# A change to a kernel

A Trainium2 kernel in raw Bass. Each change is traced through the code before it is run; then its result is given, and at the end why.

## The inputs

From the reference program:

~~~python
D_MODEL = 1024
BATCH = 1
SEQ = 256
DEPTH = 2
CHUNK = 64
Q_BLOCK = 128
ROPE_THETA = 500000.0
NORM_EPS = 1e-6
NEG_INF = -1e30
N_EVEN = (DEPTH + 1) // 2
N_ODD = DEPTH // 2
H_A = 8
Q_LORA = 256
KV_LORA = 128
NOPE_A = 64
ROPE_A = 32
V_A = 64
H_B = 8
DH_B = 64
ROT_B = DH_B // 4
H_IDX = 8
D_IDX = 32
ROT_IDX = D_IDX // 4
TOPK_MAX = 256
EVEN_SPLIT_SIZES = (Q_LORA, KV_LORA, ROPE_A, H_B * DH_B, H_B * DH_B, H_B * DH_B, H_IDX * D_IDX, D_IDX, H_IDX)
IN_EVEN = sum(EVEN_SPLIT_SIZES)
MIX_EVEN = H_A * V_A + H_B * DH_B
H_C = 8
DH_C = 64
ROT_C = DH_C // 4
IN_ODD = 3 * H_C * 2 * DH_C
MIX_ODD = H_C * 2 * DH_C
D_FF = 2816
N_EXP = 8
TOP_E = 2
D_FF_E = 3584
kernel_name = 'hybrid_mla_dsa_diffattn_moe_streaming'
_drawn_inputs = setup_inputs
def setup_inputs(seed: int = 0) -> dict:
    key = jax.random.key(seed)
    keys = jax.random.split(key, 32)
    kl = [keys[i] for i in range(32)]
    f32 = jnp.float32
    def w(i, shape, fan_in):
        return jax.random.normal(kl[i], shape, f32) * fan_in ** -0.5
    def gain(i, shape):
        return 1.0 + 0.02 * jax.random.normal(kl[i], shape, f32)
    E, O = N_EVEN, N_ODD
    return {
        'x': jax.random.normal(kl[0], (BATCH, SEQ, D_MODEL), f32),
        'ev_norm_mix': gain(1, (E, D_MODEL)),
        'ev_w_in': w(2, (E, D_MODEL, IN_EVEN), D_MODEL),
        'ev_g_q_lat': gain(3, (E, Q_LORA)),
        'ev_w_uq': w(4, (E, Q_LORA, H_A * (NOPE_A + ROPE_A)), Q_LORA),
        'ev_g_kv_lat': gain(5, (E, KV_LORA)),
        'ev_w_ukv': w(6, (E, KV_LORA, H_A * (NOPE_A + V_A)), KV_LORA),
        'ev_g_idx_k': gain(7, (E, D_IDX)),
        'ev_w_out': w(8, (E, MIX_EVEN, D_MODEL), MIX_EVEN),
        'ev_norm_ffn': gain(9, (E, D_MODEL)),
        'ev_w_gate': w(10, (E, D_MODEL, D_FF), D_MODEL),
        'ev_w_up': w(11, (E, D_MODEL, D_FF), D_MODEL),
        'ev_w_down': w(12, (E, D_FF, D_MODEL), D_FF),
        'od_norm_mix': gain(13, (O, D_MODEL)),
        'od_w_qkv': w(14, (O, D_MODEL, IN_ODD), D_MODEL),
        'od_lambda_q1': 0.1 * jax.random.normal(kl[15], (O, DH_C), f32),
        'od_lambda_k1': 0.1 * jax.random.normal(kl[16], (O, DH_C), f32),
        'od_lambda_q2': 0.1 * jax.random.normal(kl[17], (O, DH_C), f32),
        'od_lambda_k2': 0.1 * jax.random.normal(kl[18], (O, DH_C), f32),
        'od_g_sub': gain(19, (O, 2 * DH_C)),
        'od_w_out': w(20, (O, MIX_ODD, D_MODEL), MIX_ODD),
        'od_norm_ffn': gain(21, (O, D_MODEL)),
        'od_w_router': w(22, (O, D_MODEL, N_EXP), D_MODEL),
        'od_w_gate_e': w(23, (O, N_EXP, D_MODEL, D_FF_E), D_MODEL),
        'od_w_up_e': w(24, (O, N_EXP, D_MODEL, D_FF_E), D_MODEL),
        'od_w_down_e': w(25, (O, N_EXP, D_FF_E, D_MODEL), D_FF_E),
        'final_norm': gain(26, (D_MODEL,)),
    }
def setup_inputs(seed=0):
    import zlib
    import numpy as np
    out = dict(_drawn_inputs(seed))
    spreads = {}
    factors = {'ev_g_q_lat': 3.838,
     'od_norm_mix': 2.691,
     'final_norm': 22.131,
     'od_lambda_k1': 3.233,
     'od_lambda_k2': 5.143,
     'od_g_sub': 3.308,
     'od_norm_ffn': 3.071}
    for name, (base, spread) in spreads.items():
        noise = np.random.default_rng([zlib.crc32(name.encode()), seed]).standard_normal(out[name].shape)
        drawn = base * np.exp(spread * noise) if base else spread * noise
        out[name] = __import__('jax').numpy.asarray(drawn.astype(out[name].dtype))
    for name, factor in factors.items():
        out[name] = (out[name] * factor).astype(out[name].dtype)
    return out
~~~

## The kernel

This version passes the check below. Parts that the changes do not touch are left out, as marked.

~~~python
import math
from contextlib import ExitStack
import concourse.bass as bass
from concourse import mybir
ALU = mybir.AluOpType
ACT = mybir.ActivationFunctionType
AX = mybir.AxisListType
F32 = mybir.dt.float32
F32R = mybir.dt.float32r
I32 = mybir.dt.int32
U32 = mybir.dt.uint32
P = 128
S, D = 256, 1024
T = S // P
KC = D // P
# ... lines 16 to 19 left out
H = 8
NOPE, ROPE_A, V_A = 64, 32, 64
DH = 64
Q_LORA, KV_LORA = 256, 128
D_IDX = 32
D_FF, D_FF_E, N_EXP = 2816, 3584, 8
IN_EVEN = 2248
C_Q, C_KV, K_ROPE, Q_B, K_B, V_B, Q_I, K_I, W_I = 0, 256, 384, 416, 928, 1440, 1952, 2208, 2240
# ... lines 28 to 32 left out
RAW, HL = 7, 3
TW = 2048
T_UQ, T_UKV, T_OUT0 = 4, 6, 12
IN_TILES = [(0, 1), (2, 3), (5, 7), (8, 9), (10, 11)]
T_FFN = 16
FFN_STEPS = 6
T_QKV = T_FFN + 33
T_OUT1 = T_QKV + 12
# ... lines 41 to 48 left out
LAST = N_EXP - 1
# ... lines 50 to 53 left out
COEF, RECIP_1, HEAD_MS, LAM, NEG_LAM, LAST_MS = 16, 32, 64, 80, 84, 88
G_MIX0, G_QL, G_KV, G_FFN0, G_MIX1, G_SUB, G_FFN1, N_GAINS = 0, 8, 10, 11, 19, 27, 28, 36
K_ID, K_IOTA, K_TRI, K_HID, K_E, N_CONST = 0, 128, 256, 384, 768, 776
# ... lines 57 to 75 left out
def trunk(nc, a):
    x_in, consts_in, rope_in, out = a["x"], a["consts"], a["rope"], a["out"]
    with ExitStack() as ctx:
        base = 16512
        limit = 229368
        def at(name, offset, shape, dt=F32):
            return nc.alloc_sbuf_tensor_at(name, shape, dt, offset=offset).ap()
# ... lines 83 to 91 left out
        def sem(name):
            return ctx.enter_context(nc.semaphore(name))
        raw, _ = sb("raw", [P, RAW, TW])
        w_hi, _ = sb("w_hi", [P, HL, TW], F32R)
        w_lo, _ = sb("w_lo", [P, HL, TW], F32R)
        x, _ = sb("x_sb", [P, T, D])
        xt_hi, xt_at = sb("xt_hi", [P, KC, S], F32R)
        xt_lo, _ = sb("xt_lo", [P, KC, S], F32R)
        z, z_at = sb("z", [P, T, ZW])
        qa, qa_at = sb("qa", [P, T, H, NOPE + ROPE_A])
        ka, ka_at = sb("ka", [P, T, H, NOPE + ROPE_A])
        qk_t, qk_at = sb("qk_t", [P, 2, KC, S])
        idx_t, idx_at = sb("idx_t", [P, 3, S])
        sc, sc_at = sb("sc", [P, 3, 512])
        pr, pr_at = sb("pr", [P, 3, 512])
        pt, _ = sb("pt", [P, 2, 2, P])
        cst, _ = sb("cst", [P, N_CONST])
        rope, _ = sb("rope_sb", [P, T, N_ROT])
        key_mask, _ = sb("key_mask", [P, T, S])
        gains, _ = sb("gains", [P, N_GAINS])
        stat, _ = sb("stat", [P, 96])
        sums, _ = sb("sums", [P, 64])
        peak, _ = sb("peak", [P, 4, 2])
        recip, _ = sb("recip", [P, 8])
        top8, _ = sb("top8", [P, 8])
# ... lines 117 to 122 stand in the diff
        lat_hi = at("lat_hi", qk_at, [P, 3, S], F32R)
        lat_lo = at("lat_lo", qk_at + 3072, [P, 3, S], F32R)
        qb_t = at("qb_t", xt_at + 4096, [P, 4, S])
        kb_t = at("kb_t", xt_at + 12288, [P, 4, S])
        ob_hi = at("ob_hi", qk_at, [P, 4, S], F32R)
        ob_lo = at("ob_lo", qk_at + 4096, [P, 4, S], F32R)
        rope_tmp = at("rope_tmp", ka_at + 2048, [P, 2, 2 * T * H * DH // 8])
        oc_hi = at("oc_hi", qa_at, [P, 4, S], F32R)
        oc_lo = at("oc_lo", qa_at + 4096, [P, 4, S], F32R)
# ... lines 132 to 147 left out
        ident_r = at("ident_r", qa_at + 10240, [P, P], F32R)
# ... lines 149 to 162 left out
        ident = cst[:, K_ID:K_ID + P]
# ... lines 164 to 166 left out
        ones, _ = sb("ones", [P, P])
        ones_r, _ = sb("ones_r", [P, P], F32R)
        tri_r, _ = sb("tri_r", [P, P], F32R)
        iota_1, _ = sb("iota_1", [P, P])
        chose_r, _ = sb("chose_r", [P, T, 8], F32R)
        hidden = [cst[:, K_HID:K_HID + P], cst[:, K_HID + P:K_HID + P + S]]
        B = [nc.alloc_psum_tensor(f"bank{i}", [P, 512], F32).ap() for i in range(8)]
# ... lines 174 to 177 left out
        raw_landed = [sem(f"raw_landed{i}") for i in range(RAW)]
        hi_ready = sem("hi_ready")
        lo_ready = sem("lo_ready")
        tile_used = sem("tile_used")
# ... lines 182 to 196 left out
        o_filled_hi = sem("o_filled_hi")
# ... lines 198 to 207 stand in the diff
        unit_out = [sem(f"unit_out{q}") for q in range(19)]
# ... lines 209 to 214 left out
        ix_dots = sem("ix_dots")
        ix_relu = sem("ix_relu")
        ix_sum = sem("ix_sum")
# ... lines 218 to 220 left out
        mixed = sem("mixed")
# ... lines 222 to 224 left out
        o_out = sem("o_out")
# ... lines 226 to 235 left out
        wr_split = sem("wr_split")
# ... lines 237 to 312 left out
        PRE = pre_tiles()
        size_of = [c * w for c, w, _ in PRE]
        def turn_idx(g):
            return (idx_t[:, 0:2, :].rearrange("p c t -> p (c t)"), P, 512) if g == 0 else (idx_t[:, 2, :], P, S)
        def turn_a(g):
            return qk_t[0:NOPE + ROPE_A, g // 4, 2 * (g % 4):2 * (g % 4) + 2, :].rearrange("p c t -> p (c t)"), NOPE + ROPE_A, 512
        def turn_b(g):
            return (qb_t, kb_t)[g // 2][:, 2 * (g % 2):2 * (g % 2) + 2, :].rearrange("p c t -> p (c t)"), P, 512
        def turn_c(half, qk, pair):
            h = 4 * half + 2 * pair
            return qk_t[:, qk, h:h + 2, :].rearrange("p c t -> p (c t)"), P, 512
        block = ctx.enter_context(nc.Block())
        @block.sync
        def _(sp):
            sp.dma_start(x[:, :, :], x_in[0].rearrange("(b p) d -> p b d", p=P)).then_inc(x_landed, 16)
            for i, (chunks, width, src) in enumerate(PRE):
                if i >= RAW:
                    sp.wait_ge(lo_ready, i - RAW + 1)
                sp.dma_start(slot(raw, i % RAW, chunks, width), src).then_inc(raw_landed[i % RAW], 16)
# ... lines 332 to 368 left out
        def _(act):
            act.dma_start(cst[:, :], consts_in).then_inc(cst_landed, 16)
            act.dma_start(gain_rows[G_MIX0:G_MIX0 + 8, :], a["ev_norm_mix"][0].rearrange("(c p) -> c p", p=P)).then_inc(mix_landed, 16)
            def hi_part(i, size=None):
                size = size_of[i] if size is None else size
                act.wait_ge(raw_landed[i % RAW], 16 * (i // RAW + 1))
# ... lines 375 to 380 stand in the diff
                act.wait_ge(tile_used, j * JOB + g - HL + 1)
                act.activation(w_hi[:, g % HL, :], raw[:, g % RAW, :], ACT.Copy).then_inc(hi_ready, 1)
# ... lines 383 to 390 left out
            def root(c0, n):
                counts["var"] += 1
                act.wait_ge(var_ready, counts["var"])
                act.activation(stat[:, c0:c0 + n], stat[:, c0:c0 + n], ACT.Sqrt).then_inc(root_ready, 1)
# ... lines 395 to 413 left out
            def in_unit(q):
                c0, c1 = IN_COLS[q]
                act.wait_ge(tile_used, IN_TILES[q][1] + 1)
                act.activation(z[:, 0, c0:c1], B[2 * (q % 2)][:, 0:c1 - c0], ACT.Copy, scale=stat[:, 0:1]).then_inc(unit_out[q], 1)
# ... lines 418 to 424 left out
            def fill_o(layer, half, b):
                dst = (xt_hi, ob_hi, oc_hi, ob_hi)[2 * layer + half]
                act.wait_ge(o_t, 4 * layer + 2 * half + b + 1)
                act.activation(dst[:, 0:4, b * P:b * P + P], B[o_bank(half, b)].rearrange("p (c t) -> p c t", c=4), ACT.Copy,
                               scale=gains[:, G_SUB:G_SUB + 1] if layer else 1.0).then_inc(o_filled_hi, 1)
# ... lines 430 to 468 left out
            for q in range(2):
                src = B[4 + 2 * q].rearrange("p (h d) -> p h d", h=4)
# ... lines 471 to 475 left out
            def turn(first, n, dst):
                for g in range(n):
                    if (first + g) % 2 == 0:
                        act.wait_ge(turn_t, first + g + 1)
                        d, parts, width = dst(g)
                        act.activation(d, B[turn_bank(first + g)][0:parts, 0:width], ACT.Copy).then_inc(turn_s, 1)
            turn(0, 2, turn_idx)
            hi_part(9)
# ... lines 484 to 497 stand in the diff
                        nk = P * (i // H % 2 + 1)
# ... lines 499 to 501 left out
                        act.activation(pr[:, i % 3, 0:nk], sc[:, i % 3, 0:nk], ACT.Exp, bias=peak[:, i % 3, 0:1], scale=-1.0,
                                       accum_out=sums[:, i:i + 1]).then_inc(exps, 1)
                    if i >= 2:
                        v = i - 2
                        nk = P * (v // H % 2 + 1)
# ... lines 507 to 509 left out
                        act.activation(pt[:, v % 2].rearrange("p k q -> p (k q)")[:, 0:nk], B[6][:, 0:nk], ACT.Copy)\
# ... lines 511 to 536 stand in the diff
                    u = 4 * H + n
                    if i < H:
                        nk = P * (i // 4 + 1)
# ... lines 540 to 546 left out
                    if i >= 2:
                        v = u - 2
                        nk = P * ((i - 2) // 4 + 1)
                        act.wait_ge(probs_t, v + 1)
                        act.wait_ge(pv, v - 1)
# ... lines 552 to 566 stand in the diff
            fill_o(0, 1, 0)
            hi_part(T_FFN)
# ... lines 569 to 574 left out
            act.activation(ones_r, ones, ACT.Copy).then_inc(wr_split, 1)
# ... lines 576 to 621 left out
            turn(16, 2, lambda g: turn_c(0, 1, g))
            hi_part(T_QKV + 7)
# ... lines 624 to 667 stand in the diff
            fill_block(0, lambda c: G_FFN1 + c)
# ... lines 669 to 756 left out
        def _(pool):
# ... lines 758 to 793 left out
            def rotate_unit(k):
                c0 = QKV_COLS[k]
                pool.wait_ge(unit_out[11 + k], 2)
# ... lines 797 to 813 stand in the diff
                .then_inc(late_landed, 16)
            pool.dma_start(gain_row, a["od_norm_ffn"].to_broadcast([P, D])).then_inc(gain_row_landed, 16)
# ... lines 816 to 828 left out
        def _(dve):
            steps = [0]
            def link(ins):
                steps[0] += 1
                ins.then_inc(v_step, 1)
                dve.wait_ge(v_step, steps[0])
            def lo_part(i):
                size = size_of[i]
# ... lines 837 to 842 stand in the diff
                dve.tensor_tensor(w_lo[:, g % HL, :], raw[:, g % RAW, :], w_hi[:, g % HL, :].bitcast(F32), ALU.subtract)\
                   .then_inc(lo_ready, 1)
            counts = {"squares": 0, "root": 0, "chunks": 0, "inverse": 0}
            def inverse_root(c0, n, squared, scale=1.0):
                counts["squares"] += squared
                dve.wait_ge(squares, counts["squares"])
                dve.tensor_scalar(stat[:, c0:c0 + n], stat[:, c0:c0 + n], scale, EPS, ALU.mult, ALU.add).then_inc(var_ready, 1)
                counts["root"] += 1
                dve.wait_ge(root_ready, counts["root"])
# ... lines 852 to 868 left out
            def in_unit(q):
                c0, c1 = IN_COLS[q]
                dve.wait_ge(tile_used, IN_TILES[q][1] + 1)
                dve.tensor_scalar(z[:, 1, c0:c1], B[2 * (q % 2) + 1][:, 0:c1 - c0], stat[:, 1:2], None, ALU.mult)\
                   .then_inc(unit_out[q], 1)
# ... lines 874 to 881 left out
            def fill_o(layer, half, b):
                hi, dst = ((xt_hi, xt_lo), (ob_hi, ob_lo), (oc_hi, oc_lo), (ob_hi, ob_lo))[2 * layer + half]
                hi, dst = hi[:, 0:4, b * P:b * P + P].bitcast(F32), dst[:, 0:4, b * P:b * P + P]
                src = B[o_bank(half, b)].rearrange("p (c t) -> p c t", c=4)
                dve.wait_ge(o_filled_hi, 4 * layer + 2 * half + b + 1)
                if layer:
                    dve.scalar_tensor_tensor(dst, src, gains[:, G_SUB:G_SUB + 1], hi, ALU.mult, ALU.subtract).then_inc(o_filled_lo, 1)
                else:
                    dve.tensor_tensor(dst, src, hi, ALU.subtract).then_inc(o_filled_lo, 1)
# ... lines 891 to 912 left out
            def turn(first, n, dst):
                for g in range(n):
                    if (first + g) % 2:
                        dve.wait_ge(turn_t, first + g + 1)
                        d, parts, width = dst(g)
                        dve.tensor_copy(d, B[turn_bank(first + g)][0:parts, 0:width]).then_inc(turn_v, 1)
# ... lines 919 to 963 left out
            dve.wait_ge(tile_used, T_UKV + 1)
            for q in range(2):
                src = B[5 + 2 * q].rearrange("p (h d) -> p h d", h=4)
                dve.tensor_scalar(ka[:, 1, 4 * q:4 * q + 4, 0:NOPE], src[:, :, 0:NOPE], stat[:, 11:12], None, ALU.mult)\
                   .then_inc(unit_out[7 + q], 1)
                dve.tensor_scalar(z[:, 1, V_MLA + 256 * q:V_MLA + 256 * q + 256].rearrange("p (h d) -> p h d", h=4),
                                  src[:, :, NOPE:], stat[:, 11:12], None, ALU.mult).then_inc(unit_out[7 + q], 1)
            lo_part(8)
            turn(0, 2, turn_idx)
# ... lines 973 to 980 stand in the diff
                for s in range(2):
# ... lines 982 to 992 stand in the diff
                link(dve.max(top8[:, :], work))
                link(dve.match_replace(work, top8[:, :], work, TAKEN))
                if i % H == TOP_K // 8 - 1:
                    link(dve.tensor_scalar(work, work, TAKEN / 2, NEG, ALU.is_gt, ALU.mult))
            def leave_even(g):
                dst = o_a[:, g] if g < 2 else z[:, g - 2, Q_B:K_B]
                link(dve.reciprocal(recip[:, 0:8], sums[:, H * g:H * g + H]))
                dve.tensor_tensor(dst.rearrange("p (h d) -> p h d", h=H), B[7][:, :].rearrange("p (h d) -> p h d", h=H),
                                  recip[:, 0:8].unsqueeze(2).to_broadcast([P, H, DH]), ALU.mult).then_inc(o_out, 1)
            def attend_even(beside):
                for i in range(4 * H + 3):
                    if i < 4 * H:
                        b, nk = i // H % 2, P * (i // H % 2 + 1)
# ... lines 1006 to 1013 left out
                    if i >= 3 and (i - 3) % H == H - 1:
# ... lines 1015 to 1048 stand in the diff
            add_out(0, 0)
            fill_block(0, lambda c: G_FFN0 + c)
            add_out(0, 1)
# ... lines 1052 to 1055 left out
            def add_down(n, tiles):
                for half in range(2):
                    dve.wait_ge(tile_used, T_FFN + tiles[min(half, len(tiles) - 1)] + 1)
                    for b in range(T):
# ... lines 1060 to 1062 left out
                        part = x[:, b, 512 * half:512 * half + 512]
# ... lines 1064 to 1128 left out
            def attend_odd(half, beside):
                for i in range(H + 3):
                    n = H * half + i
                    u = 4 * H + n
                    if i < H:
                        b, nk = i // 4, P * (i // 4 + 1)
                        dve.wait_ge(scores, u + 1)
                        dve.wait_ge(exps, u - 2)
                        for c in range(2):
                            t = dve.tensor_tensor_reduce(sc[:, u % 3, c * S:c * S + nk], B[4 + c][:, 0:nk], hidden[b],
                                                         -DH ** -0.5, 3e38, ALU.add, ALU.min, peak[:, u % 3, c:c + 1])
# ... lines 1140 to 1160 stand in the diff
                dve.reciprocal(mean, mean).then_inc(inv_ready, 1)
                counts["inverse"] += 1
                dve.wait_ge(inv_ready, counts["inverse"])
                for g in range(g0, g0 + n):
                    o = z[:, g % 2, 512 * (g // 2):512 * (g // 2) + 512].rearrange("p (h d) -> p h d", h=4)
                    dve.scalar_tensor_tensor(o, o, 1.0 - LAMBDA_INIT,
                                             stat[:, HEAD_MS + 4 * g:HEAD_MS + 4 * g + 4].unsqueeze(2).to_broadcast([P, 4, 2 * DH]),
                                             ALU.mult, ALU.mult).then_inc(o_normed, 1)
# ... lines 1169 to 1185 stand in the diff
            lo_part(T_OUT1)
            dve.wait_ge(rows_cleared, 16 * (COLS + 1))
# ... lines 1188 to 1202 stand in the diff
            head_norm(3, 1)
            lo_part(T_OUT1 + 3)
            fill_o(1, 1, 1)
            dve.tensor_scalar(iota_1, iota, 1.0, None, ALU.add).then_inc(iota_ready, 1)
            dve.wait_ge(wr_split, 4)
            dve.tensor_tensor(wr_lo[:, :, :], wr[:, :, :], wr_hi[:, :, :].bitcast(F32), ALU.subtract).then_inc(wr_split_lo, 1)
# ... lines 1209 to 1399 left out
        def _(pe):
# ... lines 1401 to 1434 left out
            def in_half(q, half):
                tile, (c0, c1) = IN_TILES[q][half], IN_COLS[q]
                width = c1 - c0
                pe.wait_ge(hi_ready, tile + 1)
                for b in range(T):
                    for c in range(4):
                        kc = 4 * half + c
# ... lines 1442 to 1455 stand in the diff
                pe.wait_ge(o_filled_lo, 4 * layer + 2 * half + b + 1)
                pe.wait_ge(hi_ready, tile + 1)
# ... lines 1458 to 1464 stand in the diff
                if b == 1:
                    m.then_inc(tile_used, 1)
                elif half == 1:
                    m.then_inc(out_done, 1)
                yield
# ... lines 1470 to 1475 stand in the diff
                        pe.wait_ge(hi_ready, tile + k + 1)
# ... lines 1477 to 1481 left out
                        pe.wait_ge(lo_ready, tile + k + 1)
# ... lines 1483 to 1490 left out
            def qkv_half(k, half):
                tile = T_QKV + 2 * k + half
                pe.wait_ge(hi_ready, tile + 1)
                for b in range(T):
                    for c in range(4):
# ... lines 1496 to 1509 stand in the diff
            pe.wait_ge(gains_ready, 1)
# ... lines 1511 to 1515 left out
            pe.transpose(B[7][:, 0:N_GAINS], gain_rows[:, :], ident[0:N_GAINS, 0:N_GAINS]).then_inc(gains_t, 1)
# ... lines 1517 to 1543 left out
            def turn(first, n, source, parts=P):
                for g in range(n):
                    G = first + g
                    if 4 <= G < 10:
                        pe.wait_ge(turn_v if G % 2 else turn_s, (G - 4) // 2 + 1)
                    elif G in (12, 13, 20, 21):
                        pe.wait_ge(turn_v if G % 2 else turn_s, (G - 2) // 2 + 1)
                    for k, ap in enumerate(source(g)):
                        m = pe.transpose(B[turn_bank(G)][0:parts, k * P:k * P + P], ap, ident)
                    m.then_inc(turn_t, 1)
            def heads_a(g):
                src = (qa, ka)[g // 4]
                return [src[:, b, h, :] for h in (2 * (g % 4), 2 * (g % 4) + 1) for b in range(T)]
# ... lines 1557 to 1562 stand in the diff
            pe.wait_ge(rot_ready, 1)
            for q in (7, 8):
# ... lines 1565 to 1590 stand in the diff
                for i in range(4 * H + 3):
                    if i < 4 * H:
                        b, h, nk = i // H % 2, i % H, P * (i // H % 2 + 1)
# ... lines 1594 to 1625 left out
            def fill_o(layer, half, b):
                pe.wait_ge(o_normed if layer else o_out, 2 * half + b + 1)
                if layer:
                    o = z[:, b, 512 * half:512 * half + 512]
                else:
                    o = o_a[:, b, :] if half == 0 else z[:, b, Q_B:K_B]
                for c in range(4):
                    m = pe.transpose(B[o_bank(half, b)][:, c * P:c * P + P], o[:, c * P:c * P + P], ident)
                m.then_inc(o_t, 1)
            def out0_first():
                for b in range(T):
                    for q in range(2):
# ... lines 1638 to 1652 stand in the diff
                    fill_o(0, 0, 1)
# ... lines 1654 to 1660 stand in the diff
            all_of(out_half(0, 1, 0, 0))
            fill_o(0, 1, 1)
# ... lines 1663 to 1753 left out
            def attend_odd(half, beside):
                for i in range(H + 3):
# ... lines 1756 to 1771 left out
                    if i >= 3:
                        v, b, h = u - 3, (i - 3) // 4, 4 * half + (i - 3) % 4
                        pe.wait_ge(probs_out, v + 1)
                        if (i - 3) % 4 == 0:
                            pe.wait_ge(o_out, 4 + 2 * half + b)
                        for k in range(b + 1):
                            m = pe.matmul(B[7][:, 2 * DH * (h % 4):2 * DH * (h % 4) + 2 * DH], pt[:, v % 2, k, :],
                                          z[:, k, 2 * D + 2 * DH * h:2 * D + 2 * DH * h + 2 * DH], start=(k == 0), stop=(k == b))
# ... lines 1780 to 1809 stand in the diff
                for b in range(T):
                    for q in range(2):
                        yield from out_half(1, 0, b, q)
# ... lines 1813 to 1831 stand in the diff
            all_of(out_half(1, 1, 0, 1))
# ... lines 1833 to 1995 left out
~~~

## The check

Each version is built for the chip and then run in the instruction-level simulator with its race detector on. The run must end, and the outputs must be finite and agree with the reference within bounds. A version can fail by a data race, a semaphore race, a deadlock, NaN or inf, wrong values, a read of memory that it has not written, or a refusal by the build. The simulator fills memory that was never written with NaN and refuses most reads of bytes that still belong to an earlier tile. The race detector takes semaphore waits and drains, with what follows from them, as order. Queue order serves between TensorE's matmuls and transposes, except in the row-tile case below; on another engine it does not order a compute instruction's write after an earlier compute instruction's read, whatever the distance. It also counts as data races, when nothing orders them, two engines on one PSUM bank and 32-partition quadrant, reads included; two matmuls from different row tiles of one tiling mode into one bank and quadrant; and two Pool instructions in which different Q7 cores both read or both write the same 16 partitions, the cores being counted from each operand's start partition. A wait on an engine's compute instruction covers its earlier compute instructions. Most reads of SBUF or PSUM bytes last written under another tensor's name are refused, padding included.

## Change 1, to the kernel above

~~~diff
--- before.py
+++ after.py
@@ -117,6 +117,7 @@
         over, _ = sb("over", [P, 5], I32)
         rows, _ = sb("rows", [P, 4 * T], U32)
         slot_rows = nc.dram_tensor("slot_rows", [SLOTS, D], F32, kind="Internal").ap()
+        ix_b1 = [at("ix_b1_0", ka_at, [P, 512]), at("ix_b1_1", ka_at + 4096, [P, 512])]
         xn = at("xn", z_at + 16384, [P, T, D])
         sg = at("sg", z_at, [P, T, 512])
         hh = at("hh", z_at + 4096, [P, T, 512])
@@ -198,10 +199,7 @@
         o_filled_lo = sem("o_filled_lo")
         out_done = sem("out_done")
         last_down = sem("last_down")
-        coef_ready = sem("coef_ready")
         o_normed = sem("o_normed")
-        weighed = sem("weighed")
-        o_squares = sem("o_squares")
         x_added = sem("x_added")
         p_step = sem("p_step")
         qk_roped = sem("qk_roped")
@@ -375,6 +373,23 @@
                 if i >= HL:
                     act.wait_ge(tile_used, i - HL + 1)
                 act.activation(w_hi[:, i % HL, 0:size], raw[:, i % RAW, 0:size], ACT.Copy).then_inc(hi_ready, 1)
+            def hi_piece(i, c):
+                n = size_of[i] // 4
+                if c == 0:
+                    act.wait_ge(raw_landed[i % RAW], 16 * (i // RAW + 1))
+                    act.wait_ge(tile_used, i - HL + 1)
+                part = act.activation(w_hi[:, i % HL, n * c:n * c + n], raw[:, i % RAW, n * c:n * c + n], ACT.Copy)
+                if c == 3:
+                    part.then_inc(hi_ready, 1)
+            def hi_pieces(i, plan):
+                for tile, first in plan:
+                    if first <= i < first + 4:
+                        hi_piece(tile, i - first)
+            def hi_halves(i, plan):
+                for tile, first in plan:
+                    if first <= i < first + 2:
+                        hi_piece(tile, 2 * (i - first))
+                        hi_piece(tile, 2 * (i - first) + 1)
             def job_hi(j, i):
                 g = T_MOE + i
                 act.wait_ge(raw_landed[g % RAW], j * (16 * JOB // RAW) + 16 * (g // RAW + 1))
@@ -484,14 +499,19 @@
             in_unit(2)
             turn(2, 8, turn_a)
             hi_part(10)
-            for k in range(8):
+            def dots_relu(k):
                 act.wait_ge(ix_dots, k + 1)
-                if k >= 3:
-                    act.wait_ge(ix_sum, 2 * (k - 2))
-                n = 2 * P * (k // 4 + 1)
-                act.activation(sc[:, k % 3, 0:n], B[4 + k % 4][:, 0:n], ACT.Relu, scale=(H * D_IDX) ** -0.5).then_inc(ix_relu, 1)
-                if k == 5:
-                    hi_part(11)
+                if k < 4:
+                    if k == 3:
+                        act.wait_ge(ix_sum, 2)
+                    dst, src = sc[:, k % 3, 0:2 * P], B[4 + k][:, 0:2 * P]
+                else:
+                    if k >= 6:
+                        act.wait_ge(ix_sum, 2 * (k - 1))
+                    dst, src = ix_b1[k % 2], B[k % 2]
+                act.activation(dst, src, ACT.Relu, scale=(H * D_IDX) ** -0.5).then_inc(ix_relu, 1)
+            for k in range(4):
+                dots_relu(k)
             def attend_even(beside):
                 for i in range(4 * H + 2):
                     if i < 4 * H:
@@ -511,26 +531,21 @@
                            .then_inc(probs_out, 1)
                     beside(i)
             def beside_even(i):
-                if i == 1:
+                if i < 4:
+                    dots_relu(4 + i)
+                elif i == 4:
                     in_unit(3)
-                elif i == 2:
-                    hi_part(T_OUT0)
-                elif i == 8:
-                    hi_part(T_OUT0 + 1)
+                elif i == 12:
+                    turn(10, 2, turn_b)
                 elif i == 13:
-                    in_unit(4)
-                elif i == 14:
-                    turn(10, 2, turn_b)
-                elif i == 15:
                     turn(12, 2, lambda g: turn_b(g + 2))
                 elif i == 16:
+                    in_unit(4)
+                elif i == 17:
                     fill_o(0, 0, 0)
-                elif i == 17:
-                    hi_part(T_OUT0 + 2)
                 elif i == 21:
                     fill_o(0, 0, 1)
-                elif i == 29:
-                    hi_part(T_OUT0 + 3)
+                hi_pieces(i, [(11, 5), (T_OUT0, 9), (T_OUT0 + 1, 13), (T_OUT0 + 2, 18), (T_OUT0 + 3, 28)])
             def attend_odd(half, beside):
                 for i in range(H + 2):
                     n = H * half + i
@@ -552,15 +567,6 @@
                         act.activation(pt[:, v % 2].rearrange("p k q -> p (k q)")[:, 0:nk], B[6][:, 0:nk], ACT.Copy)\
                            .then_inc(probs_out, 1)
                     beside(i)
-            def head_squares(g):
-                b, half = g % 2, g // 2
-                act.wait_ge(o_out, 4 + g + 1)
-                for h in range(4):
-                    o = z[:, b, 512 * half + 2 * DH * h:512 * half + 2 * DH * h + 2 * DH]
-                    if g or h:
-                        act.wait_ge(o_squares, 4 * g + h)
-                    act.activation(z[:, b, D:D + 2 * DH], o, ACT.Square, scale=(2 * DH) ** -0.5,
-                                   accum_out=stat[:, HEAD_MS + 4 * g + h:HEAD_MS + 4 * g + h + 1]).then_inc(o_squares, 1)
             act.wait_ge(lam_dots, 2)
             act.activation(stat[:, LAM:LAM + 2], stat[:, LAM:LAM + 2], ACT.Exp).then_inc(lam_exp, 1)
             attend_even(beside_even)
@@ -624,44 +630,30 @@
             def beside_first(i):
                 if i == 1:
                     qkv_unit(2)
-                elif i == 2:
-                    hi_part(T_QKV + 8)
-                elif i == 4:
-                    hi_part(T_QKV + 9)
                 elif i == 6:
                     qkv_unit(3)
-                    hi_part(T_QKV + 10)
-                elif i == 8:
-                    head_squares(0)
-                elif i == 9:
-                    hi_part(T_QKV + 11)
+                hi_halves(i, [(T_QKV + 8, 2), (T_QKV + 9, 4), (T_QKV + 10, 6), (T_QKV + 11, 8)])
             attend_odd(0, beside_first)
             qkv_unit(4)
             turn(18, 2, lambda g: turn_c(1, 0, g))
-            head_squares(1)
             root(HEAD_MS, 8)
             turn(20, 2, lambda g: turn_c(1, 1, g))
             hi_part(T_OUT1)
             def beside_second(i):
                 if i == 1:
                     qkv_unit(5)
-                    hi_part(T_OUT1 + 1)
                 elif i == 3:
                     fill_o(1, 0, 0)
-                elif i == 4:
-                    hi_part(T_OUT1 + 2)
                 elif i == 6:
                     fill_o(1, 0, 1)
-                elif i == 8:
-                    head_squares(2)
-                    root(HEAD_MS + 8, 4)
+                hi_halves(i, [(T_OUT1 + 1, 1), (T_OUT1 + 2, 4)])
             attend_odd(1, beside_second)
-            act.activation(ident_r, ident, ACT.Copy).then_inc(wr_split, 1)
+            root(HEAD_MS + 8, 4)
             fill_o(1, 1, 0)
-            head_squares(3)
             root(HEAD_MS + 12, 4)
             hi_part(T_OUT1 + 3)
             fill_o(1, 1, 1)
+            act.activation(ident_r, ident, ACT.Copy).then_inc(wr_split, 1)
             act.wait_ge(late_landed, 32)
             act.activation(wr_hi[:, :, :], wr[:, :, :], ACT.Copy).then_inc(wr_split, 1)
             job_hi(0, 0)
@@ -797,17 +789,8 @@
                 rotate(z[:, :, c0:c0 + 512].rearrange("p b (n d) -> p b n d", n=H), H)
             rotate_unit(0)
             rotate_unit(1)
-            for n in range(2 * H):
-                u, nk = 4 * H + n, P * (n // 4 % 2 + 1)
-                pool.wait_ge(coef_ready, n + 1)
-                p_0, p_1 = pr[:, u % 3, 0:nk], pr[:, u % 3, S:S + nk]
-                pool.tensor_scalar(p_1, p_1, stat[:, COEF + n:COEF + n + 1], None, ALU.mult).then_inc(weighed, 1)
-                pool.wait_ge(weighed, n + 1)
-                pool.tensor_tensor(p_0, p_0, p_1, ALU.add).then_inc(mixed, 1)
-                if n == 6:
-                    rotate_unit(3)
-                elif n == 7:
-                    rotate_unit(4)
+            rotate_unit(3)
+            rotate_unit(4)
             pool.wait_ge(o_out, 8)
             pool.dma_start(wr[:, :, :], a["od_w_router"][0].rearrange("(c p) e -> p c e", p=P)).then_inc(late_landed, 16)
             pool.dma_start(final_gain[:, :], a["final_norm"].rearrange("(o d) -> o d", o=1).to_broadcast([P, D]))\
@@ -837,6 +820,23 @@
                 dve.wait_ge(hi_ready, i + 1)
                 dve.tensor_tensor(w_lo[:, i % HL, 0:size], raw[:, i % RAW, 0:size], w_hi[:, i % HL, 0:size].bitcast(F32),
                                   ALU.subtract).then_inc(lo_ready, 1)
+            def lo_piece(i, c):
+                n = size_of[i] // 4
+                if c == 0:
+                    dve.wait_ge(hi_ready, i + 1)
+                part = dve.tensor_tensor(w_lo[:, i % HL, n * c:n * c + n], raw[:, i % RAW, n * c:n * c + n],
+                                         w_hi[:, i % HL, n * c:n * c + n].bitcast(F32), ALU.subtract)
+                if c == 3:
+                    part.then_inc(lo_ready, 1)
+            def lo_pieces(i, plan):
+                for tile, first in plan:
+                    if first <= i < first + 4:
+                        lo_piece(tile, i - first)
+            def lo_halves(i, plan):
+                for tile, first in plan:
+                    if first <= i < first + 2:
+                        lo_piece(tile, 2 * (i - first))
+                        lo_piece(tile, 2 * (i - first) + 1)
             def job_lo(j, i):
                 g = T_MOE + i
                 dve.wait_ge(hi_ready, j * JOB + g + 1)
@@ -973,8 +973,7 @@
             lo_part(9)
             in_unit(2)
             turn(2, 8, turn_a)
-            lo_part(10)
-            for k in range(8):
+            def index_sum(k):
                 b, r = k // 4, k % 4
                 nk = P * (b + 1)
                 dve.wait_ge(ix_relu, k + 1)
@@ -982,11 +981,12 @@
                     h = r + 4 * s
                     if r or s:
                         dve.wait_ge(ix_sum, 2 * k + s)
-                    dve.scalar_tensor_tensor(key_mask[:, b, 0:nk], sc[:, k % 3, s * nk:s * nk + nk], z[:, b, W_I + h:W_I + h + 1],
+                    src = ix_b1[k % 2][:, s * nk:s * nk + nk] if b else sc[:, k % 3, s * nk:s * nk + nk]
+                    dve.scalar_tensor_tensor(key_mask[:, b, 0:nk], src, z[:, b, W_I + h:W_I + h + 1],
                                              key_mask[:, b, 0:nk] if r or s else hidden[b], ALU.mult, ALU.add).then_inc(ix_sum, 1)
-                if k == 6:
-                    lo_part(11)
-            dve.wait_ge(ix_sum, 2 * H)
+            for k in range(4):
+                index_sum(k)
+            dve.wait_ge(ix_sum, H)
             def top_k(i):
                 b, nk = i // H, P * (i // H + 1)
                 work = key_mask[:, b, 0:nk]
@@ -1015,34 +1015,30 @@
                         dve.wait_ge(pv, i - 2)
                         leave_even((i - 3) // H)
             def beside_even(i):
-                if i < 4 * H and i % (2 * H) < H:
-                    top_k(i if i < H else i - H)
-                if i == 0:
+                if i < 4:
+                    index_sum(4 + i)
+                elif i == 4:
                     in_unit(3)
-                elif i == 3:
-                    lo_part(T_OUT0)
-                elif i == 9:
-                    lo_part(T_OUT0 + 1)
-                elif i == 10:
+                elif i == 12:
+                    dve.wait_ge(ix_sum, 2 * H)
+                    turn(10, 2, turn_b)
+                elif i == 13:
+                    turn(12, 2, lambda g: turn_b(g + 2))
+                elif i == 16:
+                    in_unit(4)
+                elif i == 18:
+                    fill_o(0, 0, 0)
+                elif i == 22:
+                    fill_o(0, 0, 1)
+                elif i == 28:
                     dve.wait_ge(lam_exp, 1)
                     link(dve.tensor_tensor(stat[:, LAM + 2:LAM + 3], stat[:, LAM + 1:LAM + 2], stat[:, LAM:LAM + 1], ALU.subtract))
                     link(dve.tensor_scalar(stat[:, NEG_LAM:NEG_LAM + 1], stat[:, LAM + 2:LAM + 3], -LAMBDA_INIT, None, ALU.add))
-                elif i == 13:
-                    in_unit(4)
-                elif i == 14:
-                    turn(10, 2, turn_b)
-                elif i == 15:
-                    turn(12, 2, lambda g: turn_b(g + 2))
-                elif i == 17:
-                    fill_o(0, 0, 0)
-                elif i == 18:
-                    lo_part(T_OUT0 + 2)
-                elif i == 22:
-                    fill_o(0, 0, 1)
-                elif i == 30:
-                    lo_part(T_OUT0 + 3)
                 elif i == 34:
                     fill_o(0, 1, 0)
+                if 4 <= i < 20:
+                    top_k(i - 4)
+                lo_pieces(i, [(10, 4), (11, 9), (T_OUT0, 13), (T_OUT0 + 1, 19), (T_OUT0 + 2, 24), (T_OUT0 + 3, 30)])
             attend_even(beside_even)
             lo_part(T_FFN)
             fill_o(0, 1, 1)
@@ -1140,21 +1136,31 @@
                         t.then_inc(masked, 1)
                     if 1 <= i <= H:
                         m = n - 1
-                        k = 4 * H + 2 * m
+                        k, v = 4 * H + 2 * m, u - 1
+                        nk = P * ((i - 1) // 4 + 1)
                         dve.wait_ge(exps, u)
                         link(dve.reciprocal(stat[:, RECIP_1 + m:RECIP_1 + m + 1], sums[:, k + 1:k + 2]))
-                        dve.scalar_tensor_tensor(stat[:, COEF + m:COEF + m + 1], sums[:, k:k + 1], stat[:, RECIP_1 + m:RECIP_1 + m + 1],
-                                                 stat[:, NEG_LAM:NEG_LAM + 1], ALU.mult, ALU.mult).then_inc(coef_ready, 1)
+                        link(dve.scalar_tensor_tensor(stat[:, COEF + m:COEF + m + 1], sums[:, k:k + 1],
+                                                      stat[:, RECIP_1 + m:RECIP_1 + m + 1], stat[:, NEG_LAM:NEG_LAM + 1],
+                                                      ALU.mult, ALU.mult))
+                        dve.scalar_tensor_tensor(pr[:, v % 3, 0:nk], pr[:, v % 3, S:S + nk], stat[:, COEF + m:COEF + m + 1],
+                                                 pr[:, v % 3, 0:nk], ALU.mult, ALU.add).then_inc(mixed, 1)
                     beside(i)
                     if i in (6, 10):
                         g = 2 * half + (i - 6) // 4
                         dve.wait_ge(pv, u - 2)
-                        dve.tensor_copy(z[:, g % 2, 512 * half:512 * half + 512], B[7][:, :]).then_inc(o_out, 1)
+                        o = z[:, g % 2, 512 * half:512 * half + 512]
+                        dve.tensor_copy(o, B[7][:, :]).then_inc(o_out, 1)
+                        dve.wait_ge(o_out, 4 + g + 1)
+                        for h in range(4):
+                            part = o[:, 2 * DH * h:2 * DH * h + 2 * DH]
+                            one = dve.tensor_tensor_reduce(z[:, g % 2, D + 2 * DH * h:D + 2 * DH * h + 2 * DH], part, part, 1.0 / (2 * DH), 0.0,
+                                                           ALU.mult, ALU.add, stat[:, HEAD_MS + 4 * g + h:HEAD_MS + 4 * g + h + 1])
+                        link(one)
             def head_norm(g0, n):
                 sum_0 = sums[:, 4 * H + 8 * g0:4 * H + 8 * (g0 + n)].rearrange("p (h c) -> p h c", c=2)[:, :, 0]
                 mean = stat[:, HEAD_MS + 4 * g0:HEAD_MS + 4 * (g0 + n)]
                 link(dve.scalar_tensor_tensor(recip[:, 0:4 * n], sum_0, EPS, sum_0, ALU.mult, ALU.mult))
-                dve.wait_ge(o_squares, 4 * (g0 + n))
                 dve.tensor_tensor(mean, mean, recip[:, 0:4 * n], ALU.add).then_inc(var_ready, 1)
                 counts["root"] += 1
                 dve.wait_ge(root_ready, counts["root"])
@@ -1169,17 +1175,11 @@
             def beside_first(i):
                 if i == 1:
                     qkv_unit(2)
-                elif i == 3:
-                    lo_part(T_QKV + 8)
-                elif i == 5:
-                    lo_part(T_QKV + 9)
                 elif i == 6:
                     qkv_unit(3)
-                elif i == 7:
-                    lo_part(T_QKV + 10)
+                lo_halves(i, [(T_QKV + 8, 3), (T_QKV + 9, 5), (T_QKV + 10, 7), (T_QKV + 11, 9)])
             attend_odd(0, beside_first)
             qkv_unit(4)
-            lo_part(T_QKV + 11)
             turn(18, 2, lambda g: turn_c(1, 0, g))
             head_norm(0, 2)
             turn(20, 2, lambda g: turn_c(1, 1, g))
@@ -1188,15 +1188,12 @@
             def beside_second(i):
                 if i == 1:
                     qkv_unit(5)
-                elif i == 2:
-                    lo_part(T_OUT1 + 1)
                 elif i == 4:
                     fill_o(1, 0, 0)
-                elif i == 5:
-                    lo_part(T_OUT1 + 2)
                 elif i == 7:
                     fill_o(1, 0, 1)
-                elif i == 9:
+                lo_halves(i, [(T_OUT1 + 1, 2), (T_OUT1 + 2, 5)])
+                if i == 9:
                     head_norm(2, 1)
             attend_odd(1, beside_second)
             fill_o(1, 1, 0)
@@ -1442,14 +1439,16 @@
                         chunk_filled(kc, q == 0 and b == 0)
                         with_hi(B[2 * (q % 2) + b][:, 0:width], xt_hi[:, kc, b * P:b * P + P], xt_lo[:, kc, b * P:b * P + P],
                                 hi_of(tile, c, width), kc == 0)
-                    yield
+                        if c % 2:
+                            yield
                 pe.wait_ge(lo_ready, tile + 1)
                 for b in range(T):
                     for c in range(4):
                         kc = 4 * half + c
                         m = with_lo(B[2 * (q % 2) + b][:, 0:width], xt_hi[:, kc, b * P:b * P + P], lo_of(tile, c, width), kc == KC - 1)
-                m.then_inc(tile_used, 1)
-                yield
+                    if b == 1:
+                        m.then_inc(tile_used, 1)
+                    yield
             def out_half(layer, half, b, q):
                 tile = (T_OUT0, T_OUT1)[layer] + 2 * half + q
                 o_hi, o_lo = ((xt_hi, xt_lo), (ob_hi, ob_lo), (oc_hi, oc_lo), (ob_hi, ob_lo))[2 * layer + half]
@@ -1458,7 +1457,8 @@
                 for c in range(4):
                     with_hi(B[2 * q + b][:, :], o_hi[:, c, b * P:b * P + P], o_lo[:, c, b * P:b * P + P], hi_of(tile, c, 512),
                             half == 0 and c == 0)
-                yield
+                    if c % 2:
+                        yield
                 pe.wait_ge(lo_ready, tile + 1)
                 for c in range(4):
                     m = with_lo(B[2 * q + b][:, :], o_hi[:, c, b * P:b * P + P], lo_of(tile, c, 512), half == 1 and c == 3)
@@ -1470,6 +1470,9 @@
             def all_of(pieces):
                 for _ in pieces:
                     pass
+            def some_of(pieces, n):
+                for _ in range(n):
+                    next(pieces)
             def first_unit(tile, base, added, n_added):
                 for b in range(T):
                     for k in range(2):
@@ -1496,14 +1499,16 @@
                         kc = 4 * half + c
                         with_hi(B[2 * (k % 2) + b][:, :], xt_hi[:, kc, b * P:b * P + P], xt_lo[:, kc, b * P:b * P + P],
                                 hi_of(tile, c, 512), kc == 0)
-                    yield
+                        if c % 2:
+                            yield
                 pe.wait_ge(lo_ready, tile + 1)
                 for b in range(T):
                     for c in range(4):
                         kc = 4 * half + c
                         m = with_lo(B[2 * (k % 2) + b][:, :], xt_hi[:, kc, b * P:b * P + P], lo_of(tile, c, 512), kc == KC - 1)
-                m.then_inc(tile_used, 1)
-                yield
+                    if b == 1:
+                        m.then_inc(tile_used, 1)
+                    yield
             pe.wait_ge(cst_landed, 16)
             pe.wait_ge(mix_landed, 16)
             pe.transpose(B[7][:, 0:8], gain_rows[0:8, :], ident[0:8, 0:8]).then_inc(gains_t, 1)
@@ -1557,6 +1562,8 @@
             def dense():
                 for q in (3, 4):
                     pe.wait_ge(unit_out[q - 2], 2)
+                    if q == 4:
+                        pe.wait_ge(ix_relu, 8)
                     for half in range(2):
                         yield from in_half(q, half)
             ahead = dense()
@@ -1565,26 +1572,24 @@
                 pe.wait_ge(unit_out[q], 4)
             turn(0, 2, lambda g: [z[:, b, Q_I + c * P:Q_I + c * P + P] for c in range(2) for b in range(T)] if g == 0
                  else [z[:, b, K_REP:K_REP + P] for b in range(T)])
-            next(ahead)
+            some_of(ahead, 2)
             pe.wait_ge(rot_ready, 2)
             turn(2, 4, heads_a, NOPE + ROPE_A)
-            next(ahead)
+            some_of(ahead, 2)
             turn(6, 4, lambda g: heads_a(g + 4), NOPE + ROPE_A)
-            next(ahead)
+            some_of(ahead, 2)
             pe.wait_ge(turn_s, 5)
             pe.wait_ge(turn_v, 5)
-            for b in range(T):
+            def index_dots(b, r, bank):
                 nk = P * (b + 1)
                 for s in range(2):
-                    for r in range(4):
-                        if s == 0 and b:
-                            pe.wait_ge(ix_relu, r + 1)
-                        m = pe.matmul(B[4 + r][:, s * nk:s * nk + nk], idx_t[32 * r:32 * r + 32, s, b * P:b * P + P],
-                                      idx_t[32 * r:32 * r + 32, 2, 0:nk], start=True, stop=True)
-                        if s:
-                            m.then_inc(ix_dots, 1)
-                next(ahead)
-            pe.wait_ge(ix_relu, 8)
+                    m = pe.matmul(B[bank][:, s * nk:s * nk + nk], idx_t[32 * r:32 * r + 32, s, b * P:b * P + P],
+                                  idx_t[32 * r:32 * r + 32, 2, 0:nk], start=True, stop=True)
+                m.then_inc(ix_dots, 1)
+            for r in range(4):
+                index_dots(0, r, 4 + r)
+            some_of(ahead, 2)
+            pe.wait_ge(ix_relu, 4)
             def head(qk, h):
                 return qk[DH * (h % 2):DH * (h % 2) + DH, h // 2, :]
             def attend_even(beside):
@@ -1638,15 +1643,19 @@
                         yield from out_half(0, 0, b, q)
             ahead_out = out0_first()
             def beside_even(i):
-                if i in (0, 2, 4, 6, 8, 10, 12):
-                    next(ahead)
-                elif i == 13:
+                if i < 4:
+                    if i == 0:
+                        pe.wait_ge(unit_out[2], 2)
+                    elif i >= 2:
+                        pe.wait_ge(ix_relu, 3 + i)
+                    index_dots(1, i, i % 2)
+                elif i == 12:
                     pe.wait_ge(unit_out[3], 2)
                     pe.wait_ge(qk_roped, 1)
                     turn_qk(10)
-                elif i == 14:
+                elif i == 13:
                     turn_qk(12)
-                elif i == 15:
+                elif i == 17:
                     pe.wait_ge(unit_out[4], 2)
                     fill_o(0, 0, 0)
                 elif i == 20:
@@ -1654,7 +1663,9 @@
                 elif i == 33:
                     pe.wait_ge(masked, 4 * H)
                     fill_o(0, 1, 0)
-                if i in (18, 20, 22, 24, 26, 28, 30, 32):
+                if i < 16:
+                    next(ahead)
+                elif 19 <= i < 31:
                     next(ahead_out)
             attend_even(beside_even)
             all_of(ahead_out)
@@ -1780,30 +1791,26 @@
                         m.then_inc(pv, 1)
                     beside(i)
             ahead = dense()
-            next(ahead)
+            some_of(ahead, 2)
             pe.wait_ge(qk_roped, 2)
             turn_heads(14, 0, 0)
-            next(ahead)
-            next(ahead)
+            some_of(ahead, 4)
             pe.wait_ge(qk_roped, 3)
             turn_heads(16, 0, 1)
-            next(ahead)
+            some_of(ahead, 2)
             pe.wait_ge(turn_s, 9)
             pe.wait_ge(turn_v, 9)
             def beside_first(i):
-                for _ in range((1, 1, 2, 1, 2, 1, 2, 1, 2, 1, 0)[i]):
-                    next(ahead)
-                if i == 1:
+                if i == 2:
                     pe.wait_ge(unit_out[13], 2)
+                some_of(ahead, (2, 2, 3, 3, 3, 3, 3, 3, 3, 3, 0)[i])
             attend_odd(0, beside_first)
-            next(ahead)
             pe.wait_ge(qk_roped, 4)
             turn_heads(18, 1, 0)
-            next(ahead)
-            next(ahead)
+            some_of(ahead, 6)
             pe.wait_ge(qk_roped, 5)
             turn_heads(20, 1, 1)
-            next(ahead)
+            some_of(ahead, 2)
             pe.wait_ge(turn_s, 11)
             pe.wait_ge(turn_v, 11)
             def out1_first():
@@ -1813,19 +1820,17 @@
             ahead_out = out1_first()
             def beside_second(i):
                 if i < 2:
-                    next(ahead)
+                    some_of(ahead, 2)
                 elif i == 2:
                     pe.wait_ge(unit_out[15], 2)
                     fill_o(1, 0, 0)
                     pe.wait_ge(unit_out[16], 2)
                 elif i == 5:
-                    next(ahead_out)
                     fill_o(1, 0, 1)
-                elif i >= 6 and i < 9:
-                    next(ahead_out)
+                if i >= 4:
+                    some_of(ahead_out, (2, 1, 2, 1, 1, 1, 1)[i - 4])
             attend_odd(1, beside_second)
-            next(ahead_out)
-            next(ahead_out)
+            some_of(ahead_out, 2)
             fill_o(1, 1, 0)
             all_of(ahead_out)
             all_of(out_half(1, 1, 0, 0))
~~~

### Trace

1. Hunks in order.
- New `ix_b1`: two [P,512] fp32 views at `ka_at` and `ka_at + 4096`. Semaphores `coef_ready`, `weighed` and `o_squares` go.
- ACT: `hi_piece`/`hi_pieces`/`hi_halves` split tiles into quarters. The index relus split 4 + 4, the last four reading B[0]/B[1] into `ix_b1`. `beside_even` is rescheduled, `head_squares` is removed, and `root(HEAD_MS + 8, 4)` and `ident_r` move.
- Pool: the probability mixing loop goes and `rotate_unit(3)`/`(4)` follow directly.
- - DVE: `lo_piece` helpers, `index_sum`, `top_k` at i=4..19, mixing in one `scalar_tensor_tensor`, head squares by `tensor_tensor_reduce`.
- PE: generators yield more often (`in_half` and `qkv_half` 6, `out_half` 3). `index_dots` for b=1 goes to banks 0/1. `turn_qk(10)`/`(12)` move to i=12/13, and `next(ahead)` runs for i < 16.

2. Do the `ix_b1` bytes collide? `ka` is 2·8·96·4 = 6144 bytes. The views take 0..2048 and 4096..6144, and `rope_tmp` takes 2048..4096. PE's `ka` transposes precede `index_dots`, and ACT writes after `act.wait_ge(ix_dots, k + 1)`. Relu k=6 waits `ix_sum` 10, the end of `index_sum(4)`; k=7 waits 12. Both views are free when reused.

3. Row tiles in banks 0/1: r=0 and r=2 both use bank 0. At i=2 PE waits `ix_relu` 3+2 = 5, so relu k=4 has read r=0's result. At i=3 it waits 6. Unit 4 also uses banks 0/1 and starts after `pe.wait_ge(ix_relu, 8)`. Unit 2's evacuation is covered by `unit_out[2]` at i=0. No conflict.

4. Does the i=0..3 cycle stall? PE beside(0) gives `ix_dots` 5, ACT beside(0) gives `ix_relu` 5, DVE beside(0) gives `ix_sum` 10. ACT's k=6 needs 10 and PE's beside(2). Each wait looks back, so this proceeds.

5. Count the even `ahead`. Each `in_half` gives four hi steps (b=0 c=0,1; b=0 c=2,3; b=1 c=0,1; b=1 c=2,3) and two lo steps. Units 3 and 4 give 24. Before attention `some_of(ahead, 2)` runs four times, 8 steps. The rest run at i=0..15. Unit 3 ends with step 12 at i=3. Unit 4 half 0 is steps 13..18 at i=4..9, and half 1 is steps 19..24 at i=10..15. Tile 10's lo ends on DVE at i=7, needed at i=8. Tile 11's hi ends at i=8, needed at i=10; its lo ends at i=12, needed at i=14. The tiles agree.

6. What do half 1's steps read at i=10..15? `kc = 4 * half + c` gives kc 4..7 of `xt_hi` and `xt_lo` in the hi part, and `xt_hi` kc 4..7 again in the lo part. `xt_hi` is 8·256·4 = 8192 bytes, so kc 4..7 lie at `xt_at + 4096`..8192.

7. What else lies there? `qb_t = at("qb_t", xt_at + 4096, [P, 4, S])` is those same bytes. `kb_t` at `xt_at + 12288` is kc 4..7 of `xt_lo`, provided `xt_lo` follows `xt_hi` directly. Formerly `dense` ended at i=12 (5 steps before, 7 during), and the transposes came at i=13. PE queue order plus `turn_t` then put every reader before the writers.

8. Run i=12 after the change. PE issues `turn_qk(10)` first and signals `turn_t`. It then calls `next(ahead)`: 8 + 13 = step 21, unit 4 half 1, b=1, c=0,1. This reads `xt_hi[:, 4, 128:256]` and `xt_hi[:, 5, 128:256]`. ACT at i=12 runs `turn(10, 2, turn_b)`. G=10 is even, so ACT copies into `qb_t[:, 0:2, :]`, which is `xt_hi` kc 4,5. ACT waits only `turn_t` 11, signalled before step 21's matmuls. Can another wait order them? PE waits for nothing of ACT's copy before step 21, and none of ACT's waits at i=12 concerns step 21. The write and the reads are unordered.

9. Follow on. At i=13 G=12 and G=13 wait `turn_s` and `turn_v` for (G-2)//2+1 = 6, so PE is then behind both i=12 copies. Step 22 reads `xt_hi` kc 6,7, now last written as `qb_t[:, 2:4]` by DVE. Steps 23 and 24 at i=14,15 read `xt_hi` kc 4..7 again. Those would be reads under another name, and wrong products. They come later than the race of step 8.

10. Remaining places. `top_k` runs at i=4..19: b=0 is finished at i=11, b=1 at i=19, with `ix_sum` 16 waited at i=12. Before the change the b=1 mask was finished only at i=23, so its use starts later. `out0_first` gives 4·3 = 12 steps at i=19..30. Tile 12 is used at i=27, before ACT's tile 15 at i=28.

11. Odd layer. `dense` must give 48 steps: 8 + 28 + 8 + 4 = 48. `hi_halves` for T_QKV+8..+11 need tiles +5..+8 used, at PE i=1, 3, 5, 7; ACT starts them at i=2, 4, 6, 8. `ahead_out` gives 9 + 2 + 1 = 12. The root for `head_norm(2, 1)` is met by ACT after its loop, which does not need DVE past i=9.

12. Odd mixing and squares. DVE waits `exps` u, links the coefficient, then mixes in place; PE's wait on `mixed` is in left-out lines, but the count stays 16. The squares write `z` columns D..D+512, K of the first half, whose transposes precede the scores already awaited. Scale 1/(2·DH) matches the former squared scale, and `link(one)` covers all four statistics.

13. Weighing: the certain fault is the early `turn_b`, three steps before unit 4's last use of `xt_hi` kc 4..7. The unordered pair at i=12 is met first, ahead of the ordered overwritten reads of i=13..15. The forecast is a data race, with the foreign-name read as the nearest alternative.

Verdict before the run: it fails with a data race (chance of passing: 4 in 100).

### Result

The version read memory that it had not written, or went out of bounds.

~~~text
RuntimeError: Attempt to read data for sbuf tensor xt_hi_53 (id: 10) accessed memory that's potentially conflicting with
  - qb_t_81 (line 82, 
~~~

## Trying a fix

Steps 8 and 9 found it: `xt_hi` is read where `qb_t` was last written, bytes `xt_at + 4096` onward. Steps 21 to 24 of `dense` must precede `turn_qk(10)`, and both turns must still end by i=15, since i=16 scores from `qb_t`. The message is cut after "line 82".

~~~diff
--- before.py
+++ after.py
@@ -536,7 +536,7 @@
                 elif i == 4:
                     in_unit(3)
-                elif i == 12:
+                elif i == 14:
                     turn(10, 2, turn_b)
-                elif i == 13:
+                elif i == 15:
                     turn(12, 2, lambda g: turn_b(g + 2))
                 elif i == 16:
@@ -1022,6 +1022,7 @@
                 elif i == 12:
                     dve.wait_ge(ix_sum, 2 * H)
+                elif i == 14:
                     turn(10, 2, turn_b)
-                elif i == 13:
+                elif i == 15:
                     turn(12, 2, lambda g: turn_b(g + 2))
                 elif i == 16:
@@ -1650,9 +1651,9 @@
                         pe.wait_ge(ix_relu, 3 + i)
                     index_dots(1, i, i % 2)
-                elif i == 12:
+                elif i == 14:
                     pe.wait_ge(unit_out[3], 2)
                     pe.wait_ge(qk_roped, 1)
                     turn_qk(10)
-                elif i == 13:
+                elif i == 15:
                     turn_qk(12)
                 elif i == 17:
@@ -1664,6 +1665,6 @@
                     pe.wait_ge(masked, 4 * H)
                     fill_o(0, 1, 0)
-                if i < 16:
-                    next(ahead)
+                if i < 14:
+                    some_of(ahead, 1 + i // 12)
                 elif 19 <= i < 31:
                     next(ahead_out)
~~~

The sixteen steps now run as one each at i=0..11 and two each at i=12 and 13, so `turn_t` 11 follows every reader of `xt_hi` and `xt_lo`. Tile 11's lo, complete on DVE at i=12, is awaited by PE at i=13. ACT and DVE copy at i=14 and 15, and DVE keeps its `ix_sum` wait at i=12. The remaining risk is a later fault in the odd layer, or a left-out wait at i=16, likely on the turn counts. Chance of passing: 80 in 100.

The patched version deadlocked.

~~~text
DeadlockException: Deadlock detected!
simulate(): machine quiescent with 19 timeline(s) still parked — deadlock:
  Core 0: DVE waits for ACT, ACT waits for DVE.
  The program has branches, so an instruction said to be still to come may never run.
  Core 0: DVE is stuck at I-3126 (TensorTensor, kernel.py:827): hi_ready (Sem111) is 15 and must be >= 16. ACT I-1530 (Activation, kernel.py:381) would add 1, but comes 4 instructions after I-1525, where ACT is stuck; 133 more instructions would add to it.
  Core 0: ACT is stuck at I-1525 (EventSemaphore, just before kernel.py:522): masked (Sem166) is 31 and must be >= 32. DVE I-8789 (ISA, kernel.py:1009) would add 1, but comes 3 instructions after I-3126, where DVE is stuck; 16 more instructions would add to it.
  Core 0: SP is stuck at I-166 (DMACopy, kernel.py:329): lo_ready (Sem112) is 15 and must be >= 16. DVE I-3132 (TensorTensor, kernel.py:
~~~

### A second try, on top of the first

The read of `qb_t` bytes is gone: the run now reaches i=30, where a second fault of change 1 shows. ACT's `hi_pieces` starts tile 15, `T_OUT0 + 3`, at 28, so `hi_piece(15, 3)`, which alone raises `hi_ready` to 16, runs at i=31. DVE's `lo_pieces` starts the same tile at 30, and `lo_piece(15, 0)` waits there for 16. ACT's i=31 first needs `masked` 32, which DVE gives only at its own i=31: each engine waits for the other. A repair needs DVE to ask no earlier than i=31, after giving that `masked`. Starting the lo pieces at 31 does so, leaves ACT's slot wait on `tile_used` alone, and still fits four pieces in i=31..34. Every other printed pair of plans starts lo no earlier than the step of the last hi piece.

~~~diff
--- before.py
+++ after.py
@@ -1040,5 +1040,5 @@
                 if 4 <= i < 20:
                     top_k(i - 4)
-                lo_pieces(i, [(10, 4), (11, 9), (T_OUT0, 13), (T_OUT0 + 1, 19), (T_OUT0 + 2, 24), (T_OUT0 + 3, 30)])
+                lo_pieces(i, [(10, 4), (11, 9), (T_OUT0, 13), (T_OUT0 + 1, 19), (T_OUT0 + 2, 24), (T_OUT0 + 3, 31)])
             attend_even(beside_even)
             lo_part(T_FFN)
~~~

At i=31 DVE signals `masked` 32 before it waits for `hi_ready` 16, so ACT can finish the tile's last quarter. The pieces end at i=34, the last turn of DVE's loop, and `fill_o(0, 1, 0)` there needs nothing of tile 15. The odd layer's halves meet within one step at i=3, 5, 7 and 9 in the first half and at i=2 and 5 in the second, after whatever mask and mixing DVE has in that step, so they should pass. What remains is a fault in the odd layer, not yet reached by a run. Chance of passing: 77 in 100.

The patched version passed the check.

The runs confirm both cures: the refused read went with the first patch, the deadlock with the second; neither was run on a chip. The four hunks of the first were never tested apart. The patch gives up some spreading: steps 21 to 24 go two to an iteration, the turns come two iterations later. Starting ACT's tile 15 at 27, with the lo pieces left at 30, looks possible too (not run), so the second try's "A repair needs DVE to ask no earlier than i=31" is too strong.

The first try's "since i=16 scores from `qb_t`" rests on left-out lines. Its "every reader of `xt_hi` and `xt_lo`" is false: `out_half(0, 0, ...)` reads chunks 0..3 from i=19. The readers in `dense()` are covered, among them the last reads of chunks 4..7 before the two views are written.

## Why change 1 failed

The rule is the check's own: most reads of SBUF or PSUM bytes last written under another tensor's name are refused. Before the change, queue order and the wait on `turn_t` put the turn copies behind the last step of `dense()`. By the code, a chip would be harmed: steps 22 to 24 would multiply attention operands as normalised input (not run).

The second fault has another rule: an engine may wait only for what its partner can finish before needing anything that this engine gives after that wait. Formerly ACT split tile 15 whole at i=29 and DVE followed at i=30.

The trace in hindsight. Steps 6 to 9 found the cause of the first message. Step 13 went wrong: "The unordered pair at i=12 is met first, ahead of the ordered overwritten reads of i=13..15."

That assumed the race report must precede the name check because its pair is earlier in the loop. The unordered pair does stand in the printed code, but nothing printed ranks its report first. Step 9 had shown, through `elif G in (12, 13, 20, 21)`, that step 22 always comes after both copies, so a read that the check refuses stood on every schedule.

Step 10 compared tile 12's last use with ACT's start on tile 15, which holds, but no step compared ACT's plan for that tile with DVE's. Step 5 had counted the pieces of tiles 10 and 11, but only against PE's need of them. The patched version moves the turns behind the last step of `dense()` and starts tile 15's lo pieces later.

To carry over. When a generator is split into more yields, recount where its last steps land and compare them with the first write to every view aliased onto its operands. If a semaphore-ordered read by a matmul then follows a write under another name, count that refusal as certain unless another report ends the run first, and do not assume that an earlier unordered pair will be that report. When work is split over iterations on two engines, compare the last piece of each producer with the first piece of its consumer, tile by tile.
